# A change to a kernel

A Trainium2 kernel in Tile. Each change is traced through the code before it is run; then its result is given, and at the end why.

## The inputs

From the reference program:

~~~python
D_MODEL = 1024
BATCH = 1
SEQ = 2048
DEPTH = 1
DEC_BATCH = 8
DEC_SEQ = 1
PAST_LEN = 16384
PAGE_SIZE = 128
D_MIX = D_MODEL
D_A = D_MIX // 2
N_HEADS_A = 8
HEAD_DIM_A = D_A // N_HEADS_A
CHUNK = 128
N_HEADS_B = 8
QK_NOPE_DIM = 64
QK_ROPE_DIM = 32
V_HEAD_DIM = 64
D_B = N_HEADS_B * V_HEAD_DIM
Q_RANK = 384
KV_RANK = 256
D_IN = 2 * D_A + Q_RANK + KV_RANK + QK_ROPE_DIM
D_FF = 2816
CONV_W = 3
ROPE_THETA = 10000.0
EPS = 1e-6
Q_BLOCK = 128
ATTN_SCALE = (QK_NOPE_DIM + QK_ROPE_DIM) ** -0.5
kernel_name = 'hybrid_gmlp_mla_convffn_step'
_first_inputs = setup_inputs
_narrow_inputs = setup_inputs
~~~

The reference program's inputs, by name, type and shape:

~~~text
x_prompt: float32 [1, 2048, 1024]
x_sample: float32 [8, 1, 1024]
cache_kv_latent: float32 [1, 1280, 128, 256]
cache_k_rope: float32 [1, 1280, 128, 32]
state_ffn_conv: float32 [1, 8, 2, 5632]
page_table: int32 [8, 128]
g_mix: float32 [1, 1024]
w_in: float32 [1, 1024, 1696]
g_sgu: float32 [1, 512]
w_spatial: float32 [1, 8, 128, 128]
b_spatial: float32 [1, 8, 128]
g_q: float32 [1, 384]
w_uq: float32 [1, 384, 8, 96]
g_kv: float32 [1, 256]
w_uk: float32 [1, 256, 8, 64]
w_uv: float32 [1, 256, 8, 64]
g_out_a: float32 [1, 512]
g_out_b: float32 [1, 512]
w_out: float32 [1, 1024, 1024]
g_ffn: float32 [1, 1024]
w_up: float32 [1, 1024, 5632]
w_conv: float32 [1, 3, 5632]
b_conv: float32 [1, 5632]
w_down: float32 [1, 2816, 1024]
g_final: float32 [1024]
~~~

## The kernel

This version passes the check below. Parts that the changes do not touch are left out, as marked.

~~~python
from contextlib import ExitStack
import numpy as np
import concourse.bass as bass
import concourse.tile as tile
from concourse import mybir
F32 = mybir.dt.float32
F32R = mybir.dt.float32r
I32 = mybir.dt.int32
AF = mybir.ActivationFunctionType
ALU = mybir.AluOpType
AX = mybir.AxisListType
SPE = mybir.EngineType.SP
D = 1024
SEQ = 2048
# ... lines 15 to 21 left out
FF = 2816
NF = FF // 128
# ... lines 24 to 27 left out
NEG = -1.0e30
# ... lines 29 to 34 left out
TA = 7
# ... lines 36 to 39 left out
T4, T5, T6 = 5, 3, 6
G_MIX, G_Q, G_KV, G_OUT, G_FFN, G_FIN, W_CONV, B_CONV, B_SP = 0, 8, 11, 13, 21, 29, 37, 169, 213
N_GAIN = 221
SWAP = [(i + RD // 2) % RD for i in range(RD)]
def build(tc, A):
    nc = tc.nc
    pe, dve, act, pool = nc.tensor, nc.vector, nc.scalar, nc.gpsimd
    PSUM, DRAM = bass.MemoryType.PSUM, bass.MemoryType.DRAM
    def f(ap):
        return ap.bitcast(F32)
# ... lines 50 to 56 left out
    def mkpool(stack, name, bufs, space=None):
        kw = {} if space is None else {"space": space}
        return stack.enter_context(tc.tile_pool(name=name, bufs=bufs, reuse_waits="tile", **kw))
# ... lines 60 to 67 left out
    def copy(out, in_):
        act.activation(out, in_, AF.Copy)
    top = ExitStack()
    const = top.enter_context(tc.tile_pool(name="const", bufs=1))
# ... lines 72 to 86 left out
    epst = const.tile([128, 1], F32, name="epst")
# ... lines 88 to 91 left out
    def g(base, k):
        return gn[:, base + k:base + k + 1]
# ... lines 94 to 100 left out
    def split_to(hi, lo, src, lo_eng=None):
        copy(hi, src)
        (lo_eng or dve).tensor_sub(lo, src, f(hi))
# ... lines 104 to 107 left out
        act.activation(out, ps, AF.Sqrt, scale=1.0 / n, bias=epst[:, 0:1])
# ... lines 109 to 128 left out
    with ExitStack() as B:
        wp = mkpool(B, "b_w", 1)
        sb = mkpool(B, "b_s", 2)
# ... lines 132 to 134 left out
        CB = 256
# ... lines 136 to 234 left out
        def samples_q():
# ... lines 236 to 245 left out
            hs = hsx
# ... lines 247 to 263 left out
                t = sb.tile([NS, 512], F32, tag="t1", bufs=1, name="s_t")
# ... lines 265 to 302 left out
            qn = sb.tile([NS, 512], F32, tag="s1", name="s_qn")
# ... lines 304 to 307 left out
            qr = sb.tile([NS, 2, H, RD], F32, tag="s1", name="s_qr")
# ... lines 309 to 337 left out
        def s2(c):
# ... lines 339 to 356 left out
            def rope():
                p1 = pair(wq, 3, 4, cqh, cql)
                t1 = sb.tile([128, 2, CB], F32, tag="t1", bufs=1, name="t1")
                dve.tensor_mul(t1, p1, cs[:, 0, :].unsqueeze(1).to_broadcast([128, 2, CB]))
                t2 = sb.tile([128, 2, CB], F32, tag="t2", bufs=1, name="t2")
# ... lines 362 to 393 left out
        def take(it, n=1):
            for _ in range(n):
                if next(it, 0) == 0:
                    return
# ... lines 398 to 526 left out
    st = {"wait": 0.0, "done": False, "pool": mkpool(smp, "s_pg", SL), "slots": SL, "per": PA}
    def sample_stream():
# ... lines 529 to 534 left out
        pos = {"page": 0, "stage": 0}
# ... lines 536 to 538 left out
        def plan():
            if pos["stage"] == len(todo):
                return None
            s, kind = todo[pos["stage"]]
            u = (s, kind, pos["page"], 4)
            pos["page"] += u[3]
            if pos["page"] == NPG:
                pos["page"], pos["stage"] = 0, pos["stage"] + 1
# ... lines 547 to 551 left out
        def load_wx():
            k = 8 - left.pop()
# ... lines 554 to 556 left out
        def pump():
            while held["n"] < st["slots"]:
                if not pending:
# ... lines 560 to 563 left out
                    pending.extend((u, queue[-1][1], b) for b in range(4))
                (s, kind, p0, n), got, b = pending.pop(0)
# ... lines 566 to 580 left out
        def units(s, kind):
            done = 0
            while done < NPG:
# ... lines 584 to 587 left out
                (s_, kind_, p0, n), cts = queue.pop(0)
                assert (s_, kind_) == (s, kind) and len(cts) == 4
# ... lines 590 to 603 left out
        for s in range(2):
# ... lines 605 to 610 left out
            for unit in units(s, 0):
# ... lines 612 to 616 left out
                ps = sps.tile([128, 512], F32, tag="sc", name="sc")
                for m in range(9):
                    for b in range(4):
                        bb = 4 * s + b
                        o = ps[32 * b:32 * b + 32, 0:N]
# ... lines 622 to 627 left out
                dve.tensor_scalar(out=S[:, p0 * 32:p0 * 32 + N], in0=ps[:, 0:N], scalar1=1.0, scalar2=tops[:, j - 1:j] if j else NEG,
                                  op0=ALU.mult, op1=ALU.max, accum_out=tops[:, j:j + 1])
# ... lines 630 to 632 left out
            ps = sps.tile([128, 512], F32, tag="sc", name="scn")
            for b in range(4):
                bb = 4 * s + b
                o = ps[32 * b:32 * b + 32, 0:1]
# ... lines 637 to 642 left out
            for b in range(4):
                dve.tensor_copy(S[32 * b:32 * b + 8, 4096:4097], ps[32 * b:32 * b + 8, 0:1])
# ... lines 645 to 660 left out
            act.activation(nm, p2[:, 0:1], AF.Copy, scale=-SCALE)
            lsums = sc_p.tile([128, 8], F32, tag="lss", bufs=1, name="lsums")
            for j in range(8):
                e = S[:, j * 512:j * 512 + 512 + (j == 7)]
                act.activation(e, e, AF.Exp, scale=SCALE, bias=nm[:, 0:1], accum_out=lsums[:, j:j + 1])
                yield 1500
            lsum = sc_p.tile([128, 1], F32, tag="ls", name="ls")
            dve.tensor_reduce(lsum, lsums, AX.X, ALU.add)
            yield 8000
            p2 = yield from over_g(lsum, ALU.add)
# ... lines 671 to 684 left out
            def turned(p0):
# ... lines 686 to 688 left out
                copy(pT, pp[:, 0:128])
# ... lines 690 to 715 left out
            for b in range(4):
                dve.tensor_scalar(out=ol[32 * b:32 * b + 8, :], in0=po[32 * b:32 * b + 8, 0:256],
                                  scalar1=rd[32 * b:32 * b + 8, 0:1], scalar2=None, op0=ALU.mult)
# ... lines 719 to 723 left out
            copy(olT.rearrange("p a b h -> p (a b h)"), pp[:, 0:256])
# ... lines 725 to 731 left out
            copy(o_all[:, :, 4 * s:4 * s + 4], pp[0:64, 0:32].rearrange("p (h b) -> p h b", h=H))
# ... lines 733 to 740 left out
        dve.tensor_reduce(ss, sq.rearrange("p k t -> p t k"), AX.X, ALU.add)
# ... lines 742 to 744 left out
        dve.tensor_scalar(out=ss, in0=pp[:, 0:NS], scalar1=1.0 / DA, scalar2=EPS, op0=ALU.mult, op1=ALU.add)
        pool.tensor_tensor(out=ss, in0=ss, in1=mhalf[:, 0:1].to_broadcast([128, NS]), op=ALU.pow)
        for k in range(4):
            dve.scalar_tensor_tensor(out=mixs[:, 4 + k, :], in0=ob[:, k, :], scalar=g(G_OUT, 4 + k), in1=ss, op0=ALU.mult, op1=ALU.mult)
        yield 4000
        pp = [sps.tile([128, 512], F32, tag="sc", name="xo"), spo.tile([128, 512], F32, tag="po", name="xo1")]
        for k in range(8):
            w = wx.pop(0)
# ... lines 753 to 767 left out
        aq.dma_start(out=r2_sp[:, SEQ:TOK].rearrange("a t -> t a"), in_=ss)
# ... lines 769 to 773 left out
        copy(a, p)
        aq.dma_start(out=x2_sp[:, SEQ:TOK].rearrange("(k p) t -> p k t", p=128), in_=a)
    stream = sample_stream()
    def step():
        try:
            return next(stream)
# ... lines 780 to 795 left out
    def load_k(h, r):
        kt[h, r] = t = kslot([96, 2, 512], "k", F32R)
        cs = slice(r * 512, r * 512 + 512)
# ... lines 799 to 802 left out
    def load_q(ui):
# ... lines 804 to 809 left out
        cs = slice(c * 512, c * 512 + 512)
# ... lines 811 to 814 left out
    with ExitStack() as Ax:
        wp = mkpool(Ax, "a_w", 1)
        sb = mkpool(Ax, "a_s", 2)
        pm = mkpool(Ax, "a_pm", 3, PSUM)
        pg = mkpool(Ax, "a_pq", 2, PSUM)
# ... lines 820 to 826 left out
        def tile_h(i):
            t, = XA.pop(i)
            hh = sb.tile([128, 8, 128], F32R, tag="hh", name="hh")
            hl = sb.tile([128, 8, 128], F32R, tag="hl", name="hl")
            split_to(hh, hl, t)
            HA[i] = (hh, hl)
        def split_wa(n, k, raw):
            for a in range(2):
                hi, lo = (wa[i][n][k + a] for i in range(2))
                act.activation(hi, raw[:, a, :], AF.Copy, scale=g(G_MIX, k + a))
                dve.scalar_tensor_tensor(out=lo, in0=raw[:, a, :], scalar=g(G_MIX, k + a), in1=f(hi), op0=ALU.mult, op1=ALU.subtract)
        load_rc(0)
        load_rc(1)
        load_xa(1, sb.tile([128, 8, 128], F32, tag="wr", name="xa"))
# ... lines 841 to 849 left out
        def load_ws():
# ... lines 851 to 854 left out
            split_to(ws[0], ws[1], raw)
        lws = load_ws()
        next(lws)
        def rms1(src, n, parts, sqt, eng=dve):
            ss = sb.tile([128, 1], F32, tag="ss", bufs=4, name="ss")
            act.activation(sqt, src, AF.Square, accum_out=ss[0:parts, :])
# ... lines 861 to 871 left out
        def samples_a():
# ... lines 873 to 877 left out
            v = act_in(1, sb.tile([NS, 512], F32, tag="gv", name="sv"))
            t = sb.tile([NS, 512], F32, tag="gv", name="st")
            r = rms1(v, 512, NS, sq_tile()[0:NS, :], pool)
            yield
            act.activation(v, v, AF.Copy, scale=r)
# ... lines 883 to 891 left out
            act.activation(u, u, AF.Copy, scale=r)
# ... lines 893 to 895 left out
        def gate(c, us, vh, vl):
            mix = sb.tile([128, 2, 512], F32, tag="wr", name="mix")
            for h4 in range(2):
                p = pg.tile([128, 4, 2, 64], F32, tag="g", name="gp")
                for i in range(4):
                    h = h4 * 4 + i
                    hd = slice(h * 64, h * 64 + 64)
                    mm3(p[:, i], [(ws[0][:, h, :], ws[1][:, h, :], vh[:, :, hd], vl[:, :, hd])])
                for i in range(4):
                    h = h4 * 4 + i
                    hd = slice(h * 64, h * 64 + 64)
                    dve.scalar_tensor_tensor(out=mix[:, :, hd], in0=p[:, i], scalar=g(B_SP, h), in1=us[:, :, hd], op0=ALU.add, op1=ALU.mult)
            for tt in range(2):
                r = rms1(mix[:, tt, :], 512, 128, sq_tile())
                dve.scalar_tensor_tensor(out=mix[:, tt, :], in0=mix[:, tt, :], scalar=r, in1=gs[:, 1, :], op0=ALU.mult, op1=ALU.mult)
            return mix
        def finish(c, mix):
            todo = []
            for tt in range(2):
# ... lines 915 to 918 left out
                copy(a, p)
# ... lines 920 to 925 left out
        for i in range(16):
            c, tt = divmod(i, 2)
            hh, hl = HA.pop(i)
            if i == 15:
                for it in (load_k(0, 0), load_q(0), load_k(0, 1), load_q(1)):
                    for _ in it:
# ... lines 932 to 937 left out
            if i == 1:
                next(lws, 0)
# ... lines 940 to 943 left out
            for j in (0, 1) if i == 0 else (i,) if i > 1 else ():
                p = pm.tile([128, 512], F32, tag="mm", name="pu")
                proj_a(p, *(HA[1] if j == 1 else (hh, hl)), 0)
                act.activation(us[:, j % 2, :], p, AF.Gelu, scale=RC[j][:, 0:1])
            p = pm.tile([128, 512], F32, tag="mm", name="pv")
            proj_a(p, hh, hl, 1)
            gv = sb.tile([128, 512], F32, tag="gv", name="gv")
            act.activation(gv, p, AF.Gelu, scale=RC[i][:, 0:1])
            r = rms1(gv, 512, 128, sq_tile())
            dve.scalar_tensor_tensor(out=gv, in0=gv, scalar=r, in1=gs[:, 0, :], op0=ALU.mult, op1=ALU.mult)
            split_to(vh[:, tt, :], vl[:, tt, :], gv, pool)
# ... lines 955 to 962 left out
            if i == 15:
# ... lines 964 to 966 left out
                next(su)
        mixed = (7, gate(*done))
        next(su)
        next(su)
# ... lines 971 to 974 left out
        next(su, 0)
    Wo = ExitStack()
    w0 = mkpool(Wo, "o_w0", 1)
    WO_AHEAD = 3
# ... lines 979 to 985 left out
    def load_o(ci):
        cols = slice(ci * CP, ci * CP + CP)
# ... lines 988 to 999 left out
    def split_a(ci, eng):
        hi, lo = MA[ci]
        copy(hi, f(lo))
# ... lines 1003 to 1012 left out
    def norm_scale(ci, rp, R):
# ... lines 1014 to 1016 left out
        for k in range(4):
            dve.scalar_tensor_tensor(out=o[:, k, :], in0=o[:, k, :], scalar=g(G_OUT, 4 + k), in1=R, op0=ALU.mult, op1=ALU.mult)
    def norm_split(ci, tiles, eng):
        o, rd = OR.pop(ci)
        MB[ci] = tiles
        copy(tiles[0], o)
# ... lines 1023 to 1025 left out
    with ExitStack() as At:
        sb = mkpool(At, "t_s", 2)
        psS = mkpool(At, "t_pS", 2, PSUM)
        psT = mkpool(At, "t_pT", 2, PSUM)
        psO = mkpool(At, "t_pO", 2, PSUM)
# ... lines 1031 to 1036 left out
        dve.tensor_scalar(out=mask[:, 384:512], in0=mask[:, 384:512], scalar1=NEG, scalar2=None, op0=ALU.mult)
# ... lines 1038 to 1048 left out
        def load_wo_ahead():
            for k in range(WO_AHEAD):
# ... lines 1051 to 1054 left out
                split_to(wo[0][k], wo[1][k], raw, pool)
# ... lines 1056 to 1058 left out
        def load_some(n):
            while n and jobs:
                if next(jobs[0], 0) == 0:
                    jobs.pop(0)
                else:
                    n -= 1
        def load_next(fn, h, rs):
            if h < H:
                jobs.extend(fn(h, r) for r in rs)
        def scores(ui, h, c, qb, r):
# ... lines 1069 to 1074 left out
            qs = slice(qb * 128, qb * 128 + 128)
# ... lines 1076 to 1080 left out
            init = d["mx"][:, qb, r - 1:r] if r else NEG
            if r < c:
                dve.tensor_scalar(out=s, in0=p, scalar1=1.0, scalar2=init, op0=ALU.mult, op1=ALU.max, accum_out=m)
            else:
                dve.tensor_tensor_reduce(out=s[:, 0:n], in0=p[:, 0:n], in1=mask[:, 512 - n:512], scale=1.0, scalar=init,
                                         op0=ALU.add, op1=ALU.max, accum_out=m)
                pool.tensor_scalar(out=d["nm"][:, qb:qb + 1], in0=m, scalar1=-SCALE, scalar2=None, op0=ALU.mult)
            d["S"][qb, r] = s
            fill(n * 3 / 2.4)
        def expo(ui, h, c, qb, r):
# ... lines 1091 to 1093 left out
            act.activation(s, s, AF.Exp, scale=SCALE, bias=d["nm"][:, qb:qb + 1], accum_out=d["ls"][:, qb, r:r + 1])
# ... lines 1095 to 1097 left out
        def tran(ui, h, c, kb, spare):
            d = U[ui]
            q0, o, n = span(c, kb)
            ks = slice(kb % 4 * 128, kb % 4 * 128 + 128)
# ... lines 1102 to 1106 left out
            split_to(ph[:, 0:n], pl[:, 0:n], p[:, 0:n])
            d["p", kb] = ph, pl
        def prod(ui, h, c, kb):
            d = U[ui]
            q0, o, n = span(c, kb)
            ph, pl = d.pop(("p", kb))
            if kb == 0:
                d["O"] = psO.tile([128, 512], F32, tag="o", name="o")
            v = vt[h, kb // 4][:, kb % 4, :]
            mm(d["O"][:, o:512], v, ph[:, 0:n], kb == 0, False)
            mm(d["O"][:, o:512], v, pl[:, 0:n], False, kb == 4 * c + 3)
            fill(n * 4 / 2.4)
        def out(ui):
            d = U.pop(ui)
# ... lines 1121 to 1123 left out
            copy(t, O[64:128, :])
            dve.tensor_add(t, t, O[0:64, :])
            dve.tensor_reduce(den[:, c, 4 * h:4 * h + 4], d["ls"][:, :, 0:c + 1], AX.X, ALU.add)
# ... lines 1127 to 1134 left out
        def first_norm(ci):
# ... lines 1136 to 1147 left out
            act.activation(R, rp[:, 0:CP], AF.Sqrt, scale=1.0 / DA, bias=epst[:, 0:1])
# ... lines 1149 to 1152 left out
            for k in range(4):
                dve.scalar_tensor_tensor(out=o[:, k, :], in0=o[:, k, :], scalar=g(G_OUT, 4 + k), in1=R, op0=ALU.mult, op1=ALU.mult)
                yield
            OR.pop(ci)
            MB[ci] = hi, lo = [qslot([128, 4, CP], f"mb{i}", F32R) for i in range(2)]
            for k in range(4):
                copy(hi[:, k, :], o[:, k, :])
# ... lines 1160 to 1163 left out
        jobs.extend(load_v(0, r) for r in range(4))
        load_some(99)
        for i in range(NT + DONE + int(DN)):
            if 0 <= i - PROD < NT:
                prod(*keys[i - PROD])
# ... lines 1169 to 1174 left out
            if 0 <= i - 2 < NT:
                ui, h, c, qb, r = rows[i - 2]
                if qb == 3 and r == c:
# ... lines 1178 to 1181 left out
                    elif c:
# ... lines 1183 to 1196 left out
            if i == 14:
                p = psT.tile([128, 512], F32, tag="t", name="spt")
                u = SU.pop()
                for k in range(4):
                    pe.transpose(p[:, k * NS:(k + 1) * NS], u[:, k * 128:(k + 1) * 128], ident[0:NS, 0:NS])
                copy(mixs[:, 0:4, :], p[:, 0:32].rearrange("p (k t) -> p k t", k=4))
            if i in (NT + 1, NT + 2, NT + 3):
                load_wo(WO_AHEAD + i - NT - 1)
            if i == NT + int(T0):
                load_o(seq[0])
            if i == NT + 10:
                load_a(seq[0], (w0.tile([128, 4, CP], F32R, tag="raw", bufs=1, name="ma0"), kslot([128, 4, CP], "ma1", F32R)))
            if i == NT + 20:
                split_a(seq[0], pool)
            if i >= NT + int(T1):
                next(chores, 0)
# ... lines 1213 to 1219 stand in the diff
    GATE, VAL, TMP, wts, later, dlater = {}, {}, {}, {}, [], []
    at = {"g": 0, "v": 0, "w": 0, "dl": 0, "ds": 0}
    def load_g():
        q = at["g"]
        at["g"] += 1
        if q < NU:
            GATE[q] = qslot([128, 8, 128], "graw")
            (sp if q else gq).dma_start(out=GATE[q], in_=A["w_up"][q % NF, 0])
    def load_v():
# ... lines 1229 to 1232 left out
            VAL[0], VAL[1] = t[:, 0:4], t[:, 4:8]
            return
        q, a = divmod(at["v"], 2)
        at["v"] += 1
        if q < NU:
            VAL[2 * q + a] = t = sb.tile([128, 4, 128], F32, tag="vr", bufs=3, name="vraw")
            sp.dma_start(out=t, in_=A["w_up"][q % NF, 1, :, 4 * a:4 * a + 4, :])
    def form(src):
# ... lines 1241 to 1246 stand in the diff
        at["w"] += 1
        if q == NU:
            at["w"] = i
# ... lines 1250 to 1272 stand in the diff
                later.append(load_v)
        if j == 6:
            if q:
                later.append(load_v)
            else:
                later.append(load_g)
    def load_d():
        i = at["dl"]
        at["dl"] += 1
        if i < 4 * NU // 2:
            p, m = divmod(i, 4)
            fi = 2 * p % NF
            DR[i] = t = sb.tile([128, 2, 2, 128], F32, tag="dr", bufs=2, name="draw")
            sp.dma_start(out=t.rearrange("p j m n -> p j (m n)"),
                         in_=A["w_down"][fi * 128:(fi + 2) * 128, m * 256:m * 256 + 256].rearrange("(j p) n -> p j n", p=128))
    def split_d():
        i = at["ds"]
        at["ds"] += 1
        if i < 4 * NU // 2:
            if i % (2 * NF) == 2 * NF - 2 or i == 4 * NU // 2 - 1:
                w = kslot([128, 2, 2, 2, 128], "wd", F32R)
                hi, lo = w[:, 0], w[:, 1]
            else:
                hi, lo = (sb.tile([128, 2, 2, 128], F32R, tag=t, name=t) for t in ("wdh", "wdl"))
            split_to(hi, lo, DR.pop(i), pool)
            wts["d", i] = hi, lo
            dlater.append(load_d)
# ... lines 1300 to 1306 left out
    with ExitStack() as Po:
        wp = mkpool(Po, "o_w", 1)
        sb = mkpool(Po, "o_s", 2)
        pm = mkpool(Po, "o_pm", 4, PSUM)
        pg = mkpool(Po, "o_pg", 2, PSUM)
        for i in range(2):
            wo[i].extend(wp.tile([128, 1024], F32R, name=f"wo{i}_{k}") for k in range(WO_AHEAD, 8))
        def split_wo(k):
            split_to(wo[0][k], wo[1][k], raws.pop(k))
# ... lines 1316 to 1328 left out
        def gemm(p, ci, m, ks):
            ms = slice(m * 128, m * 128 + 128)
# ... lines 1331 to 1360 left out
        def tail(ci):
            cols = slice(ci * CP, ci * CP + CP)
            gq.dma_start(out=x2_cols(ci), in_=XT.pop(ci))
            yield
            rp = pg.tile([128, 512], F32, tag="g", name="rp2")
            mm(rp[:, 0:CP], ones, ACC.pop(ci), True, True)
# ... lines 1367 to 1377 left out
        ps = [pm.tile([128, 512], F32, tag="mm", name="op0") for m in range(4)]
        for k in range(8):
            if 1 < k < 8 - WO_AHEAD:
                split_wo(k + WO_AHEAD)
            for m in range(4):
                gemm(ps[m], seq[0], m, [k])
        denom(len(units) - 1, pg.tile([128, 512], F32, tag="g", name="dT"))
        for m in range(4):
            evac(ps[m], seq[0], m)
        for j, ci in enumerate(seq):
            for m in range(8):
# ... lines 1389 to 1392 left out
                if m == 1 and j > 0:
                    done = tail(seq[j - 1])
                    next(done)
# ... lines 1396 to 1408 left out
                if m in (2, 3) and j > 0:
                    next(done)
                if m == 4 and 0 < j < 7:
                    load_x(seq[j + 1])
                if m == int(T4) and j < 7:
                    split_a(seq[j + 1], pool)
                    norm_j(j + 1)
                    if j < 6:
                        load_o(seq[j + 2])
    Wo.close()
    st["per"] = PF
# ... lines 1420 to 1426 stand in the diff
            hm = BL[b][1]
            return (0, hm), (hm, hm)
        def parts(b):
            return ends(b) if b == NB - 1 else ((0, 512),)
        slots, held = [f"h{i}" for i in range(14)], {}
        def load_h2(b):
            c0, hm = BL[b]
            H, raws = {}, {}
            old = held.copy()
            held.clear()
            h2[b] = H
            def src(k0, nk, h):
                return x2_sp[k0 * 128:(k0 + nk) * 128, c0 + h * hm:c0 + h * hm + hm].rearrange("(k p) t -> p k t", p=128)
            def new(n, dt):
                tag = slots.pop(0)
                return sb.tile([128, 4, 260], dt, tag=tag, bufs=1, name=n), tag
            def raw(n, k=slice(0, 4)):
                if n not in raws:
                    raws[n] = new("r" + n, F32)
                return raws[n][0][:, k, 0:hm]
            def b22(k):
                return xs[k // 2][:, k % 2]
            def load_r():
                R = sb.tile([128, 520], F32, tag="R", bufs=1, name="R")
                gq.dma_start(out=R[:, 0:2 * hm], in_=r2_sp[0, c0:c0 + 2 * hm].partition_broadcast(128))
                return R
            def scale(out, x, k, h):
                dve.scalar_tensor_tensor(out=out, in0=x, scalar=g(G_FFN, k), in1=R[:, h * hm:h * hm + hm], op0=ALU.mult, op1=ALU.mult)
            def whole(n):
                return [(slice(0, 4), raw(n))] if n != "B22" else [(slice(2 * i, 2 * i + 2), xs[i]) for i in range(2)]
            def hi(n):
                pair = [new(n + "h", F32R), new(n + "l", F32R)]
                H[n], held[n] = [t for t, _ in pair], [t for _, t in pair]
                for ks, x in whole(n):
                    act.activation(H[n][0][:, ks, 0:hm], x, AF.Copy)
            def lo(n, eng):
                for ks, x in whole(n):
                    eng.tensor_sub(H[n][1][:, ks, 0:hm], x, f(H[n][0][:, ks, 0:hm]))
                if n != "B22":
                    slots.append(raws.pop(n)[1])
            def free(n):
                slots.extend(old[n])
# ... lines 1469 to 1474 left out
            def temps():
                t = [sb.tile([128, 520], F32, tag=t, bufs=3, name="xk") for t in ("gh", "gl")]
                return [t[:, 0:2 * hm].rearrange("p (k t) -> p k t", k=2) for t in t]
            if b == 0:
# ... lines 1479 to 1483 left out
                for k in range(4):
                    scale(raw("B11", k), x[k][:, 0:hm], k, 0)
                    scale(raw("T3", k), x[k][:, hm:2 * hm], k, 1)
# ... lines 1487 to 1491 left out
                for k in range(4):
                    scale(b22(k), x[4 + k][:, hm:2 * hm], 4 + k, 1)
                sub("T2", "B22", "T1", dve)
                hi("T2")
                for k in range(4):
                    scale(raw("B21", k), x[4 + k][:, 0:hm], 4 + k, 0)
# ... lines 1498 to 1505 left out
            sp.dma_start(out=raw("B11"), in_=src(0, 4, 0))
# ... lines 1507 to 1511 left out
            sp.dma_start(out=raw("B21"), in_=src(4, 4, 0))
            yield
            free("T3")
            sp.dma_start(out=raw("T3"), in_=src(0, 4, 1))
            yield
            free("T1")
            for k in range(4):
                scale(raw("B11", k), raw("B11", k), k, 0)
# ... lines 1520 to 1522 left out
            for i in range(2):
                sp.dma_start(out=xs[i], in_=src(4 + 2 * i, 2, 1))
            for k in range(4):
                scale(raw("B21", k), raw("B21", k), 4 + k, 0)
            yield
            free("B22")
            for k in range(4):
                scale(raw("T3", k), raw("T3", k), k, 1)
# ... lines 1531 to 1534 left out
            for k in range(4):
                scale(b22(k), b22(k), 4 + k, 1)
# ... lines 1537 to 1558 left out
            lo("B22", pool)
            yield
        def load_y(b):
            c0, hm = BL[b]
            for m in range(8):
                m = (m + 4 * (b == 0)) % 8
                t = sb.tile([128, 520], F32, tag=f"y{m}", bufs=1, name=f"y{m}")
                (gq if b == 0 and m > 3 else sp).dma_start(out=t[:, 0:2 * hm], in_=x2_sp[m * 128:(m + 1) * 128, c0:c0 + 2 * hm])
# ... lines 1567 to 1598 stand in the diff
                    y = Y[b][m][:, o:o + nn]
                    dve.tensor_add(y, y, p[:, 0:nn])
                    fill(6 * nn / 2.4)
                if m % 2:
                    dlater.append(split_d)
# ... lines 1604 to 1617 stand in the diff
                m = i % 8
# ... lines 1619 to 1624 stand in the diff
                dve.tensor_add(y, y, ps.pop(m))
                sp.dma_start(out=x3_sp[m * 128:(m + 1) * 128, BL[b][0]:BL[b][0] + 512], in_=y)
                if m % 2 and m != 5:
                    split_d()
                    while dlater:
                        dlater.pop(0)()
                yield
        def late():
# ... lines 1633 to 1637 left out
            for o in range(0, 1536, 512):
                cols = slice(o, o + 512)
# ... lines 1640 to 1655 left out
                act.activation(acc, p, AF.Sqrt, scale=1.0 / D, bias=epst[:, 0:1])
# ... lines 1657 to 1660 left out
                for m in range(8):
                    dve.scalar_tensor_tensor(out=t, in0=t, scalar=g(G_FIN, m), in1=acc, op0=ALU.mult, op1=ALU.mult)
# ... lines 1663 to 1666 left out
                    yield
        def last_pieces(gts):
            b = NB - 1
            acc = sb.tile([128, 260], F32, tag="c0", bufs=2, name="facc")
            acc2 = sb.tile([128, 520], F32, tag="gh", bufs=3, name="facc2")
            ACC[:] = [acc, acc2]
            todo = [(o, nn, m) for o, nn in ends(b) for m in range(8)]
            ps, sqs, late = {}, [], []
# ... lines 1675 to 1686 stand in the diff
                    y = Y[b][m][:, o:o + nn]
                    acc = ACC[0][:, 0:nn]
                    dve.tensor_add(y, y, ps.pop(i - LAG)[:, 0:nn])
                    if o:
                        sq = wide("fsq")
                        act.activation(sq[:, 0:nn], y, AF.Square)
                        sqs.append(sq)
                        if m == 0:
# ... lines 1695 to 1700 left out
                    elif m == 0:
                        act.activation(acc, y, AF.Square)
                    elif m % 2:
                        if m > 3:
                            dve.tensor_add(acc2[:, 0:nn], acc2[:, 0:nn], late.pop()[:, 0:nn])
# ... lines 1706 to 1709 left out
                        elif m > 1:
# ... lines 1711 to 1716 left out
        def root(h):
            o, nn = ends(NB - 1)[h]
            if h == 0:
                t = sb.tile([128, 520], F32, tag="gl", bufs=3, name="fR")
                for i, (a, n) in enumerate(ends(NB - 1)):
# ... lines 1722 to 1725 left out
            else:
                p = SQ.pop()
            R = FR[h]
            act.activation(R, p[:, 0:nn], AF.Sqrt, scale=1.0 / D, bias=epst[:, 0:1])
# ... lines 1730 to 1734 left out
        def scale(h, m, eng, q):
            o, nn = ends(NB - 1)[h]
            c0 = BL[NB - 1][0] + o
            y = Y[NB - 1][m][:, o:o + nn]
            if eng is pool:
                pool.tensor_mul(y, y, FR[h])
                act.activation(y, y, AF.Copy, scale=g(G_FIN, m))
            else:
                dve.scalar_tensor_tensor(out=y, in0=y, scalar=g(G_FIN, m), in1=FR[h], op0=ALU.mult, op1=ALU.mult)
            q.dma_start(out=A["o_y"][m * 128:(m + 1) * 128, c0:c0 + nn], in_=y)
        def scale_pool(h, m, q):
            o, nn = ends(NB - 1)[h]
            c0 = BL[NB - 1][0] + o
            y = Y[NB - 1][m][:, o:o + nn]
            pool.tensor_mul(y, y, FR[h])
            yield
            act.activation(y, y, AF.Copy, scale=g(G_FIN, m))
            q.dma_start(out=A["o_y"][m * 128:(m + 1) * 128, c0:c0 + nn], in_=y)
        def take(it, n):
            for _ in range(n):
                if next(it, 0) == 0:
                    return
# ... lines 1757 to 1773 stand in the diff
                    fn()
                while at["w"] <= 7 * q + j + AHEAD and at["w"] < 7 * NU:
                    split_w()
                take(it, PIECES[odd][j])
                take(side, 1)
# ... lines 1779 to 1816 stand in the diff
            p = pd.tile([128, 512], F32, tag="d", name="rp3")
            R = X0[3][:, 688:688 + CP]
            mm(p[:, 0:CP], ones, ACC3, True, True)
            act.activation(R, p[:, 0:CP], AF.Sqrt, scale=1.0 / D, bias=epst[:, 0:1])
            yield
            yield
            dve.reciprocal(R, R)
            yield
            gq.dma_start(out=r2_sp[:, ci * CP:ci * CP + CP], in_=R[0:1, :])
        ACC3 = ACC.pop(seq[-1])
        h2, ACC, FR, SQ = {}, [], {}, []
        Y = {b: {} for b in range(NB)}
        none = iter(())
# ... lines 1830 to 1833 left out
        hs = load_h2(0)
        side = last_stat()
        take(hs, 3)
        take(side, 99)
        for _ in range(3):
            split_w()
        take(hs, 99)
# ... lines 1841 to 1843 left out
        it, side, slow = none, none, none
        for b in range(NB):
            if b == NB - 1:
                state = st["pool"].tile([128, 2 * NF, 3, NS], F32, tag="pg", bufs=st["slots"], name="state")
                sp.dma_start(out=state[:, :, 0:2, :], in_=A["state"])
                slow = late()
            for fi in range(NF):
                hs = none
                if fi == NF - 1 and b < NB - 1:
# ... lines 1853 to 1871 stand in the diff
                take(it, 99)
                take(hs, 99)
                it = none
                continue
            sp.dma_start(out=A["o_pconv"], in_=halo)
            sp.dma_start(out=A["o_sconv"][:, :, 0, :], in_=state[:, :, 1, :])
# ... lines 1878 to 1888 stand in the diff
                take(it, 1)
            take(r0, 9)
            take(it, 99)
            for m in DA0:
                scale(0, m, dve, sp)
            half = [scale_pool(0, m, sp) for m in range(8) if m not in DA0 + DA1]
            for t in half:
                next(t)
            r1 = root(1)
            take(r1, 1)
            for t in half:
                next(t, 0)
            take(r1, 99)
            for m in DA1:
                scale(0, m, dve, sp)
            for m in range(8):
                scale(1, m, pool if m in DA2 else dve, aq if m % 2 else sp)
    smp.close()
    top.close()
OUTS = {
    "o_y": [D, TOK], "o_plat": [KVR, SEQ], "o_pkr": [RD, SEQ], "o_pconv": [128, 2 * NF, 2],
    "o_slat": [NS, KVR], "o_skr": [NS, RD], "o_sv": [NS, DA], "o_sconv": [128, 2 * NF, 2, NS],
}
def rope_tables(pos):
    half = RD // 2
    inv = np.float32(10000.0) ** (-np.arange(half, dtype=np.float32) / half)
    ang = pos.astype(np.float32)[:, None] * inv
    c, s = np.cos(ang), np.sin(ang)
    return np.concatenate([c, c], 1), np.concatenate([-s, s], 1)
def arrange(i):
# ... lines 1919 to 1936 left out
    wu = i["w_up"][0].reshape(8, 128, 2, NF, 128)
# ... lines 1938 to 1950 left out
    co, si = rope_tables(np.arange(SEQ))
# ... lines 1952 to 1963 left out
    a["state"] = c(i["state_ffn_conv"][0].reshape(NS, 2, 2 * NF, 128).transpose(3, 2, 1, 0))
    return a
def kernel(**inputs):
# ... lines 1967 to 1979 left out
    conv = lambda t: c(t.transpose(*range(2, t.ndim), 1, 0))
    pconv = c(r["o_pconv"].transpose(2, 1, 0).reshape(1, 1, 2, 2 * FF))
    sconv = c(r["o_sconv"].transpose(3, 2, 1, 0).reshape(1, NS, 2, 2 * FF))
    return (
        c(y[:, :SEQ].T)[None],
        c(y[:, SEQ:].T)[:, None],
# ... lines 1986 to 1993 left out
~~~

## The check

Each version is built for the chip and then run in the instruction-level simulator with its race detector on. The run must end, and the outputs must be finite and agree with the reference within bounds. A version can fail by a data race, a semaphore race, a deadlock, NaN or inf, wrong values, a read of memory that it has not written, or a refusal by the build. The simulator fills memory that was never written with NaN and refuses most reads of bytes that still belong to an earlier tile. Tile gives a tile its slot at its first write; tiles of one tag take their slots in the order in which the code first writes them, while other ready work may be reordered; a deadlock over slots is found when the kernel is built.

## Change 1, to the kernel above

~~~diff
--- before.py
+++ after.py
@@ -1213,7 +1213,7 @@
             if i >= 200:
                 next(ahead, 0)
     FORMS = ("B11", "T2", "B21", "T3", "T1", "T4", "B22")
-    PIECES = ((0, 0, 1, 1, 1, 0, 0), (1, 1, 1, 1, 1, 0, 0))
+    PIECES = ((0, 0, 0, 0, 1, 1, 1), (1, 1, 1, 1, 1, 0, 0))
     BL = [(0, 256), (512, 256), (1024, 256), (1536, 260)]
     NB, AHEAD = len(BL), 5
     NU = NB * NF
@@ -1241,6 +1241,11 @@
         w = kslot([128, 2, 4, 128], "wu", F32R)
         split_to(w[:, 0], w[:, 1], src, pool)
         return w
+    def sums(A11, A21, A22):
+        for i in (1, 2):
+            TMP[i] = sb.tile([128, 4, 128], F32, tag=f"t{i}", bufs=1, name=f"t{i}")
+        dve.tensor_add(TMP[1], A21, A22)
+        dve.tensor_sub(TMP[2], TMP[1], A11)
     def split_w():
         i = at["w"]
         q, j = divmod(i, 7)
@@ -1250,23 +1255,22 @@
             return
         A11, A12 = GATE[q][:, 0:4], GATE[q][:, 4:8]
         A21, A22 = VAL[2 * q], VAL[2 * q + 1]
+        if j in (0, 2):
+            src = (A11, A12)[j // 2]
+        elif j == 1:
+            if not q:
+                sums(A11, A21, A22)
+            src = TMP[2]
+        else:
+            src = (A21, TMP[1], A22, TMP[2])[j - 3]
+        wts[i] = form(src)
+        if j == 0 and not i:
+            return
         if j == 0:
-            src = A11
-        elif j == 1:
-            TMP[1] = sb.tile([128, 4, 128], F32, tag="t1", bufs=1, name="t1")
-            TMP[2] = sb.tile([128, 4, 128], F32, tag="t2", bufs=1, name="t2")
-            dve.tensor_add(TMP[1], A21, A22)
-            dve.tensor_sub(TMP[2], TMP[1], A11)
-            src = TMP[2]
-        elif j == 2:
-            src = A12
-        elif j == 3:
+            sums(A11, A21, A22)
+        if j == 2:
             pool.tensor_sub(A21, A11, A21)
             pool.tensor_sub(TMP[2], A12, TMP[2])
-            src = A21
-        else:
-            src = (TMP[1], A22, TMP[2])[j - 4]
-        wts[i] = form(src)
         if j == 4:
             later.append(load_g)
             if q:
@@ -1420,7 +1424,7 @@
     with ExitStack() as Fx:
         one = mkpool(Fx, "f_1", 1)
         sb = mkpool(Fx, "f_s", 2)
-        pu = mkpool(Fx, "f_pu", 1, PSUM)
+        pu = mkpool(Fx, "f_pu", 4, PSUM)
         pd = mkpool(Fx, "f_pd", 2, PSUM)
         halo = one.tile([128, 2 * NF, 2], F32, name="halo")
         def ends(b):
@@ -1567,32 +1571,32 @@
                 Y[b][m] = t
                 if m % 2:
                     yield
-        def conv(b, fi, gv, p, o, m):
-            npr = min(m, max(0, SEQ - BL[b][0] - o))
-            ix = gv * NF + fi
-            w = [g(W_CONV, j * 2 * NF + ix) for j in range(3)]
+        def prompt(b, o, m):
+            return min(m, max(0, SEQ - BL[b][0] - o))
+        def conv_init(b, fi, gv, p, o, m):
+            npr, ix = prompt(b, o, m), gv * NF + fi
             c = sb.tile([128, 260], F32, tag=f"c{gv}", bufs=2, name=f"c{gv}")
             act.activation(p[:, 0:2], halo[:, ix, :], AF.Copy)
-            act.activation(c[:, 0:m], p[:, 2:2 + m], AF.Identity, scale=w[2], bias=g(B_CONV, ix))
+            act.activation(c[:, 0:m], p[:, 2:2 + m], AF.Identity, scale=g(W_CONV, 4 * NF + ix), bias=g(B_CONV, ix))
             act.activation(halo[:, ix, :], p[:, npr:npr + 2], AF.Copy)
-            for j in (1, 0):
-                dve.scalar_tensor_tensor(out=c[:, 0:npr], in0=p[:, j:j + npr], scalar=w[j], in1=c[:, 0:npr], op0=ALU.mult, op1=ALU.add)
             if m > npr:
                 act.activation(state[:, ix, 2, :], p[:, 2 + npr:2 + m], AF.Copy)
+            return c
+        def taps(b, fi, gv, p, c, o, m):
+            npr, ix = prompt(b, o, m), gv * NF + fi
+            for j in (1, 0):
+                dve.scalar_tensor_tensor(out=c[:, 0:npr], in0=p[:, j:j + npr], scalar=g(W_CONV, j * 2 * NF + ix), in1=c[:, 0:npr], op0=ALU.mult, op1=ALU.add)
+            if m > npr:
                 for j in range(2):
-                    dve.scalar_tensor_tensor(out=c[:, npr:m], in0=state[:, ix, j, :], scalar=w[j], in1=c[:, npr:m], op0=ALU.mult, op1=ALU.add)
-            return c
-        def glu(cg, cv, gt, o, m):
-            act.activation(cg[:, 0:m], cg[:, 0:m], AF.Silu)
-            dve.tensor_mul(cv[:, 0:m], cg[:, 0:m], cv[:, 0:m])
-            yield
-            split_to(gt[0][:, o:o + m], gt[1][:, o:o + m], cv[:, 0:m])
+                    dve.scalar_tensor_tensor(out=c[:, npr:m], in0=state[:, ix, j, :], scalar=g(W_CONV, j * 2 * NF + ix), in1=c[:, npr:m], op0=ALU.mult, op1=ALU.add)
         def wd(b, fi, m):
             (hi, lo) = wts["d", 4 * ((b * NF + fi) // 2) + m // 2]
             return lambda j: (hi[:, j, m % 2, :], lo[:, j, m % 2, :])
         def pieces(b, fi, gts):
             for m in range(8):
                 w = wd(b, fi, m)
+                if m == 0:
+                    gts = [G[i] for i in gts]
                 for o, nn in parts(b):
                     p = pd.tile([128, 512], F32, tag="d", name="dp")
                     mm3(p[:, 0:nn], [(*w(j), gt[0][:, o:o + nn], gt[1][:, o:o + nn]) for j, gt in enumerate(gts)])
@@ -1604,14 +1608,14 @@
                 yield
         def wide(name):
             return st["pool"].tile([128, 520], F32, tag="pg", bufs=st["slots"], name=name)
-        BANKS = ("d", "ua", "d", "ub", "ue", "uc")
+        BANKS = ("d", "u", "d", "u", "u", "u")
         def bank(i):
             t = BANKS[i % 6]
             return (pd if t == "d" else pu).tile([128, 512], F32, tag=t, name="lp")
         def ending(b, gts):
             ps = {}
             def part(m, j):
-                w, gt = wd(b, NF - 2, m)(j), gts[j]
+                w, gt = wd(b, NF - 2, m)(j), G[gts[j]]
                 mm3(ps[m], [(*w, gt[0][:, 0:512], gt[1][:, 0:512])], j == 0, j == 1)
                 fill(3 * 512 / 2.4)
             for i in (0, 1, 2, 3, 4, 8, 9, 5, 10, 11, 12, 13, 6, 14, 7, 15):
@@ -1619,6 +1623,7 @@
                 if i < 8:
                     ps[m] = bank(m)
                     part(m, 0)
+                    flush()
                     continue
                 part(m, 1)
                 y = Y[b][m][:, 0:512]
@@ -1675,12 +1680,13 @@
             LAG = 4
             def part(i, j):
                 o, nn, m = todo[i]
-                w, gt = wd(b, NF - 2, m)(j), gts[j]
+                w, gt = wd(b, NF - 2, m)(j), G[gts[j]]
                 mm3(ps[i][:, 0:nn], [(*w, gt[0][:, o:o + nn], gt[1][:, o:o + nn])], j == 0, j == 1)
             for i in range(16 + LAG):
                 if i < 16:
                     ps[i] = bank(i)
                     part(i, 0)
+                    flush()
                 if i >= LAG:
                     o, nn, m = todo[i - LAG]
                     part(i - LAG, 1)
@@ -1757,17 +1763,33 @@
         def run(it):
             for _ in it:
                 pass
+        G, defer = {}, {}
+        pos = {"t": 0}
+        def flush():
+            for fn in defer.pop(pos["t"], ()):
+                fn()
+            pos["t"] += 1
         def up(b, fi, it, side, slow, hs):
             hm, H, q = BL[b][1], h2[b], b * NF + fi
             odd, ps = fi % 2, {}
-            def prod(j, name):
+            pos["t"] = 7 * q
+            def at_slot(j, *fns):
+                defer.setdefault(7 * q + j, []).extend(fns)
+            def bank_u(j):
+                ps[j] = pu.tile([128, 512], F32, tag="u", name="up")
+            def prod(j):
                 w, (xh, xl) = wts.pop(7 * q + j), H[FORMS[j]]
-                ps[name] = p = pu.tile([128, 512], F32, tag="u" + name, name="up")
+                if j == 4:
+                    bank_u(5)
+                if j != 5:
+                    bank_u(j)
+                p = ps[j]
                 for k in range(4):
                     mm3(p[:, 2:2 + hm], [(w[:, 0, k, :], w[:, 1, k, :], xh[:, k, 0:hm], xl[:, k, 0:hm])], k == 0, k == 3)
                     fill(3 * hm / 2.4)
                 return p[:, 2:2 + hm]
             def rest(j):
+                flush()
                 todo, later[:] = later[:], []
                 dtodo, dlater[:] = dlater[:], []
                 for fn in todo + dtodo:
@@ -1779,38 +1801,55 @@
                 take(slow, 1)
                 take(hs, 1)
             s1, u2, u3 = (sb.tile([128, 260], F32, tag=t, bufs=1, name=t)[:, 0:hm] for t in ("s1", "u2", "u3"))
-            copy(s1, prod(0, "a"))
+            c = {}
+            def init(gv, h, j):
+                c[gv, h] = conv_init(b, fi, gv, ps[j], h * hm, hm)
+            def tap(gv, h, j):
+                taps(b, fi, gv, ps[j], c[gv, h], h * hm, hm)
+            def silu(h):
+                x = c[0, h][:, 0:hm]
+                act.activation(x, x, AF.Silu)
+            def gmul(h):
+                x = c[1, h][:, 0:hm]
+                dve.tensor_mul(x, c[0, h][:, 0:hm], x)
+            def ghi(h):
+                if not h:
+                    G[q] = [sb.tile([128, 520], F32R, tag=t, bufs=3, name=t) for t in ("gh", "gl")]
+                copy(G[q][0][:, h * hm:h * hm + hm], c[1, h][:, 0:hm])
+            def glo(h):
+                o = slice(h * hm, h * hm + hm)
+                dve.tensor_sub(G[q][1][:, o], c[1, h][:, 0:hm], f(G[q][0][:, o]))
+            def add(out, a, p):
+                dve.tensor_add(out, a, p)
+            copy(s1, prod(0))
             rest(0)
-            dve.tensor_add(u2, s1, prod(1, "b"))
+            add(u2, s1, prod(1))
             rest(1)
-            p = prod(2, "a")
-            dve.tensor_add(p, s1, p)
-            cg = conv(b, fi, 0, ps["a"], 0, hm)
+            p = prod(2)
+            add(p, s1, p)
+            at_slot(2, lambda: init(0, 0, 2))
+            at_slot(3, lambda: tap(0, 0, 2))
             rest(2)
-            dve.tensor_add(u3, u2, prod(3, "b"))
+            add(u3, u2, prod(3))
             rest(3)
-            p = prod(4, "c")
-            dve.tensor_add(u2, u2, p)
-            dve.tensor_add(p, u3, p)
+            p = prod(4)
+            add(u2, u2, p)
+            add(p, u3, p)
             rest(4)
-            p = prod(5, "b")
-            dve.tensor_add(p, u3, p)
-            cv = conv(b, fi, 1, ps["b"], 0, hm)
+            p = prod(5)
+            add(p, u3, p)
+            at_slot(5, lambda: silu(0), lambda: init(1, 0, 5))
+            at_slot(6, lambda: init(1, 1, 4), lambda: tap(1, 0, 5), lambda: tap(1, 1, 4))
+            rest(5)
+            p3 = prod(6)
+            at_slot(7, lambda: add(p3, u2, p3), lambda: init(0, 1, 6), lambda: gmul(0))
+            at_slot(8, lambda: ghi(0), lambda: tap(0, 1, 6))
+            at_slot(9, lambda: glo(0), lambda: silu(1))
+            at_slot(10, lambda: gmul(1), lambda: ghi(1))
+            at_slot(11, lambda: glo(1))
+            rest(6)
             if odd:
                 take(it, 99)
-            gt = [sb.tile([128, 520], F32R, tag=t, bufs=3, name=t) for t in ("gh", "gl")]
-            run(glu(cg, cv, gt, 0, hm))
-            cv = conv(b, fi, 1, ps["c"], hm, hm)
-            rest(5)
-            p = prod(6, "e")
-            dve.tensor_add(p, u2, p)
-            cg = conv(b, fi, 0, ps["e"], hm, hm)
-            last = glu(cg, cv, gt, hm, hm)
-            next(last)
-            if not (b == NB - 1 and fi == NF - 1):
-                run(last)
-            rest(6)
-            return gt, last
         def last_stat():
             yield
             ci = seq[-1]
@@ -1853,19 +1892,18 @@
                     if b == NB - 2:
                         drain()
                     hs = load_h2(b + 1)
-                gt, last = up(b, fi, it, side, slow if fi else none, hs)
+                up(b, fi, it, side, slow if fi else none, hs)
                 if b == 0 and fi == 0:
                     split_d()
                     split_d()
                 if fi == 0 and b > 0:
                     take(load_y(b), 99)
-                if fi % 2 == 0:
-                    before = gt
-                elif fi < NF - 1:
-                    it = pieces(b, fi - 1, (before, gt))
+                last2 = b * NF + fi - 1, b * NF + fi
+                if fi % 2:
+                    it = pieces(b, fi - 1, last2) if fi < NF - 1 else none
             split_d()
             if b < NB - 1:
-                it = ending(b, (before, gt))
+                it = ending(b, last2)
                 for _ in range(8):
                     take(it, 1)
                     take(hs, 1)
@@ -1878,11 +1916,9 @@
             sp.dma_start(out=A["o_sconv"][:, :, 1, :], in_=state[:, :, 2, :])
             split_d()
             assert next(slow, 0) == 0
-            it = last_pieces((before, gt))
+            it = last_pieces(last2)
             act.activation(sb.tile([128, 1], F32, tag="tw", bufs=1, name="tw"), epst, AF.Sqrt)
-            take(it, int(T6))
-            run(last)
-            take(it, int(TA))
+            take(it, int(T6) + int(TA))
             r0 = root(0)
             for _ in range(4):
                 take(r0, 1)
~~~

### Trace

**Step 1. The hunks in order.**
- `PIECES[0]` changes from `(0,0,1,1,1,0,0)` to `(0,0,0,0,1,1,1)`, so the first three pieces of a pair come later.
- `sums` and `split_w` move the writes of `TMP[1]`/`TMP[2]` (tags `t1`, `t2`, one buffer each) to the end of j=0, and the two pool subtractions to j=2.
- `pu` goes from one buffer under four tags to four buffers under tag `u`.
- `conv`/`glu` are split into `conv_init`, `taps`, `silu`, `gmul`, `ghi` and `glo`. These touch `c0`/`c1`, `halo`, `state` and `gh`/`gl`.
- `pieces`, `ending` and `last_pieces` read `G[q]`. `BANKS` is renamed, and `flush()` is added for the first parts.
- `up` queues work by slot `7*q+j`, and `rest` begins with `flush()`.
- The main loop passes `last2`. `run(last)` and the return value of `up` go away.

**Step 2. PSUM space and rotation of `u`.** The old tags ua, ub, uc and ue took 4 banks; `u` with 4 buffers takes 4, and `pd` keeps 2. In one `up`, tile 2 lives until `tap(0, 0, 2)` in slot 3. Tiles 4 and 5 live until their taps in slot 6, and tile 6 until `tap(0, 1, 6)` in slot 8. At j=6 tiles 4, 5 and 6 are live. At slot 7 the next tile 0 joins tile 6, and at slot 8 tile 1 does. `bank_u(5)` is called ahead of j=4's first write, but a slot comes with the first write, so the call reserves nothing. No cycle here.

**Step 3. `ending` over the banks.** The order is 0,1,2,3,4,8,9,5,... At i=1 the live `u` tiles are the up's tile 6 and m=1; the flush at i=1 is slot 8, which ends tile 6. At i=5 the live ones are 3, 4 and 5, since i=9 has consumed m=1. Tag `d` holds 0 and 2, and 6 follows i=8 and i=10. In `last_pieces` with LAG 4, i=5 holds u tiles 1, 3, 4, 5, exactly four. At i=7 they are 3, 4, 5, 7. The rotation fits.

**Step 4. Is `G` complete before it is read?** `glo(1)` is in slot 11. After an odd fi, the next `up` takes its first piece in `rest(4)`, whose flush is slot 11 and precedes `take(it, PIECES[odd][j])`. In `ending`, five flushes (slots 7 to 11) precede i=8, the first `part(m, 1)`. In `last_pieces`, i=4 has made five flushes before `part(0, 1)`. `part(m, 0)` reads only the previous q, already finished. Complete each time.

**Step 5. Do one-buffer and two-buffer tiles survive the deferral?** `u2` has `bufs=1`, and `add(p3, u2, p3)` sits in slot 7. The next up's `u2` is first written after `rest(0)`, whose flush is slot 7, so the old read is emitted first. `c0`: the next `init(0, 0, 2)` is slot 9, and the old c[0,0] ends in slot 7 with `gmul(0)`. `c1`: the next one is slot 12, and c[1,0] ends in slot 9. `gh`: G[3] is first written in fi=4 `rest(1)`, after pieces of (0,1) end in fi=3; G[4] joins G[2] and G[3], making three. Closures hold their own `ps`, `c`, `b`, `fi`.

**Step 6. Halo order inside an up.** For gv=0, `init(0, 0, 2)` in slot 2 precedes `init(0, 1, 6)` in slot 7. For gv=1, slot 5 precedes slot 6. Each half reads what the previous half left in `halo[:, ix, :]`.

**Step 7. `split_w`.** For q>0, `sums` at j=0 reads A21 and A22 before the in-place `pool.tensor_sub(A21, A11, A21)` at j=2. TMP[2] is formed at j=1 before it is overwritten at j=2. The old TMP[2] was last read at j=6 of the previous q. For q=0 `sums` runs at j=1 before its use. The initial load calls are left out; the visible `later` order runs loads before the next `split_w`.

**Step 8. Who writes `halo` and `state` before the outputs leave?** Take the last trip: b=3, fi=21, q=87. `up` sets `pos["t"] = 609`, and `rest(0)` to `rest(6)` flush 609 to 615, that is slots 0 to 6. `at_slot(7, lambda: add(p3, u2, p3), lambda: init(0, 1, 6), lambda: gmul(0))` is filed under 616, and nothing in `up` pops 616. The loop then ends and `split_d()` runs, which has no flush. Since b is NB-1, the next printed lines are:
- `sp.dma_start(out=A["o_pconv"], in_=halo)`
- `sp.dma_start(out=A["o_sconv"][:, :, 0, :], in_=state[:, :, 1, :])`
- `sp.dma_start(out=A["o_sconv"][:, :, 1, :], in_=state[:, :, 2, :])`

Only afterwards does `it = last_pieces(last2)` exist, and its first take makes the flush of 616.

So `init(0, 1, 6)` comes after all three DMAs in code order. With o=260 and m=260, npr = min(260, 2048-1536-260) = 252, so m > npr, and this call holds the line `act.activation(state[:, ix, 2, :], p[:, 2 + npr:2 + m], AF.Copy)` for ix=21. The state load fills only `state[:, :, 0:2, :]`. Index 2 of row 21 has no other writer among the printed lines: half 0 has npr = 260 = m and skips the copy. Gate rows 0 to 20 were written because a following `up` flushed their slot 7; value rows 22 to 43 were written in slot 6. Row 21 alone is missing.

**Step 9. Could Tile reorder this into correctness?** Dependencies follow the code's order of accesses, so the activation becomes a write after the DMA's read and must wait for it. The old code had no such gap: `cg = conv(b, fi, 0, ps["e"], hm, hm)` ran inside `up`. The DMA therefore reads 8 values per partition of `state` that nobody has written in this tile. The tile sits under tag `pg`, shared with the sample pages, so those bytes are either an earlier tile's or NaN filling. `halo[:, 21, :]` is read too, holding the tail of half 0 in place of the prompt's last two columns, which would be wrong values in `o_pconv`.

**Step 10. Weighing.** Banks, buffers, `G` and the weight sums hold. The missing flush before the output DMAs is certain on every schedule. The read of `state[:, 21, 2, :]` should be refused as memory unwritten or still another tile's; the stale `halo` column would show only in a comparison afterwards. The forecast is a failure by that read.

Verdict before the run: it reads memory that it has not written, or goes out of bounds (chance of passing: 3 in 100).

### Result

The version read memory that it had not written, or went out of bounds.

~~~text
RuntimeError: Attempt to read data for sbuf tensor state_39310 (id: 4524) accessed memory that's potentially conflicting with
  - wos_38228 (line 538, 
~~~

## Trying a fix

Step 8 of the trace found this fault, and the message's `state_39310` is its tile `state`. The conflicting `wos_38228` is an earlier tile over the same bytes; the message is cut after its line number. Slot 616 must be emitted before the output DMAs, and one `flush()` there also mends `halo`.

~~~diff
--- before.py
+++ after.py
@@ -1912,4 +1912,5 @@
                 it = none
                 continue
+            flush()
             sp.dma_start(out=A["o_pconv"], in_=halo)
             sp.dma_start(out=A["o_sconv"][:, :, 0, :], in_=state[:, :, 1, :])
~~~

After the last `rest(6)`, `pos["t"]` is 616, so the new `flush()` emits `add`, `init(0, 1, 6)` and `gmul(0)` and writes both missing pieces before the DMAs read. Slots 617 to 620 then fall to i=0 to 3 of `last_pieces`, before `part(0, 1)`; tile 6 of `u` ends one part sooner. The rotation only gets looser. A second fault, in a part of the run never reached, is the remaining risk. Chance of passing: 86 in 100.

The patched version passed the check.

The pass confirms that slot 616 emitted ahead of the output DMAs ends the refused read. The stale `halo` row never failed in a run of its own. The patched version was not run on a chip. It cures the fault and gives up little: in the last trip, `add`, `init(0, 1, 6)` and `gmul(0)` no longer follow the first part of `last_pieces`.

## Why change 1 failed

The deciding rule comes from the check as stated and from the message: most reads of bytes that still belong to an earlier tile are refused, this one among them. The message prints no index. The three calls that the patch puts ahead of the DMAs write only one part of `state`, index 2 of gate row 21, and with them there the run passes, so that is the part whose missing write was refused.

Before the change these lines were protected because the last `conv` of each `up` ran inside `up`, ahead of the DMAs in code order.

A chip would be harmed too: by the code, the DMA would ship leftover bytes, and `halo[:, 21, :]` would be stale in `o_pconv` (not run).

The trace in hindsight. The forecast was right, and step 8 decided it. The recounts agree: npr 252, eight columns, five flushes before i=8 in `ending` and before `part(0, 1)` in `last_pieces`, four live `u` tiles at i=5 and i=7 of `last_pieces`. In the patched version slot 11 falls one part sooner there, at i=3. The pass supports the closures on banks, `G` and weight sums in the simulator. Step 7 rested in part on left-out load calls. Step 9 left open whether the bytes were an earlier tile's or NaN filling; the message points to an earlier tile.

To carry over. When work is deferred to numbered slots that a later loop iteration flushes, trace the last iteration: list the slots still pending and check every reader placed between the loop's end and the next flush, output DMAs included.
